# A change to a kernel

A Trainium2 kernel in raw Bass. Each change is traced through the code before it is run; then its result is given, and at the end why.

## The inputs

From the reference program:

~~~python
D_MODEL = 1024
BATCH = 1
SEQ = 512
DEPTH = 2
N_MIXERS = 2
N_A = (DEPTH + 1) // 2
N_B = DEPTH // 2
A_HEADS = 16
A_KV_HEADS = 4
A_GROUP = A_HEADS // A_KV_HEADS
A_HEAD_DIM = 64
A_QKV = A_HEADS * A_HEAD_DIM + 2 * A_KV_HEADS * A_HEAD_DIM
WINDOW = 128
BLK = 128
B_HEADS = 16
Q_LORA = 384
KV_LORA = 256
NOPE_DIM = 64
ROPE_DIM = 32
V_DIM = 64
B_IN = Q_LORA + KV_LORA + ROPE_DIM
ROPE_THETA = 10000.0
D_FF = int(math.ceil(8 * D_MODEL / 3 / 256) * 256)
EPS = 1e-6
NEG = -1e30
kernel_name = "hybrid_swa_sink_alibi_mla_swiglu_encoder"
_drawn_inputs = setup_inputs
def setup_inputs(seed: int = 0) -> dict:
    key = jax.random.key(seed)
    ks = jax.random.split(key, 20)
    def w(k, shape, fan_in):
        return jax.random.normal(k, shape, jnp.float32) * (fan_in ** -0.5)
    def gain(k, shape):
        return 1.0 + 0.02 * jax.random.normal(k, shape, jnp.float32)
    x = jax.random.normal(ks[0], (BATCH, SEQ, D_MODEL), jnp.float32)
    offset = jax.random.randint(ks[1], (BATCH, 1), 0, 1024, dtype=jnp.int32)
    positions = offset + jnp.arange(SEQ, dtype=jnp.int32)[None, :]
    return {
        "x": x,
        "positions": positions,
        "norm_mix": gain(ks[2], (DEPTH, D_MODEL)),
        "norm_ffn": gain(ks[3], (DEPTH, D_MODEL)),
        "a_w_qkv": w(ks[4], (N_A, D_MODEL, A_QKV), D_MODEL),
        "a_sink": 0.5 * jax.random.normal(ks[5], (N_A, A_HEADS), jnp.float32),
        "a_w_o": w(ks[6], (N_A, A_HEADS * A_HEAD_DIM, D_MODEL), A_HEADS * A_HEAD_DIM),
        "b_w_in": w(ks[7], (N_B, D_MODEL, B_IN), D_MODEL),
        "b_g_q": gain(ks[8], (N_B, Q_LORA)),
        "b_g_kv": gain(ks[9], (N_B, KV_LORA)),
        "b_w_uq": w(ks[10], (N_B, Q_LORA, B_HEADS * (NOPE_DIM + ROPE_DIM)), Q_LORA),
        "b_w_ukv": w(ks[11], (N_B, KV_LORA, B_HEADS * (NOPE_DIM + V_DIM)), KV_LORA),
        "b_w_o": w(ks[12], (N_B, B_HEADS * V_DIM, D_MODEL), B_HEADS * V_DIM),
        "ffn_w_gu": w(ks[13], (DEPTH, D_MODEL, 2 * D_FF), D_MODEL),
        "ffn_w_down": w(ks[14], (DEPTH, D_FF, D_MODEL), D_FF),
        "final_norm": gain(ks[15], (D_MODEL,)),
    }
def setup_inputs(seed=0):
    import zlib
    import numpy as np
    out = dict(_drawn_inputs(seed))
    spreads = {}
    factors = {'norm_mix': 5.948,
     'norm_ffn': 2.866,
     'a_sink': 5.193,
     'b_g_q': 8.0,
     'b_g_kv': 8.0,
     'final_norm': 2.86}
    for name, (base, spread) in spreads.items():
        noise = np.random.default_rng([zlib.crc32(name.encode()), seed]).standard_normal(out[name].shape)
        drawn = base * np.exp(spread * noise) if base else spread * noise
        out[name] = __import__('jax').numpy.asarray(drawn.astype(out[name].dtype))
    for name, factor in factors.items():
        out[name] = (out[name] * factor).astype(out[name].dtype)
    return out
~~~

## The kernel

This version passes the check below. Parts that the changes do not touch are left out, as marked.

~~~python
from contextlib import ExitStack
import numpy as np
import concourse.bass as bass
from concourse import mybir
F32 = mybir.dt.float32
F32R = mybir.dt.float32r
I32 = mybir.dt.int32
ALU = mybir.AluOpType
ACT = mybir.ActivationFunctionType
AX_X = mybir.AxisListType.X
P = 128
D = 1024
KD = D // P
T = 512
# ... lines 15 to 18 left out
HD = 64
# ... lines 20 to 24 left out
FB = DFF // P
HALF = FB // 2
# ... lines 27 to 43 left out
U_K, U_WOA = 0, 2
U_FFN0 = U_WOA + KD
U_B = U_FFN0 + C_FFN
U_WOB = U_B + 4 * GROUPS
U_FFN1 = U_WOB + KD
# ... lines 49 to 78 left out
FFN_UNITS = FB - 2
UNITS_0 = HALF - 2
HK, HT = KD // 2, T // 2
QUART = HK * P
RAW_LAYER = FFN_UNITS + 2 * KD
def unit_of(layer, j):
    return FFN_UNITS * layer + j - 2
def raw_unit(layer, j):
    return RAW_LAYER * layer + (j - 2 if j < HALF else j - 2 + KD)
# ... lines 88 to 92 left out
def raw_landed(r):
    return sum(32 if raw_is_unit(i) else 16 for i in range(r % 2, r + 1, 2))
# ... lines 95 to 106 left out
def build(nc, x, positions, norm_mix, norm_ffn, a_w_qkv, a_sink, a_w_o, b_w_in, b_g_q, b_g_kv,
          b_w_uq, b_w_ukv, b_w_o, ffn_w_gu, ffn_w_down, final_norm, out):
    ctx = ExitStack()
    with ctx:
# ... lines 111 to 119 left out
        def region(start, specs):
            tiles, at = [], start
            for name, shape, dtype in specs:
                t, at = tile_at(name, shape, dtype, at)
                tiles.append(t)
            return tiles
# ... lines 126 to 155 left out
        w_start = scratch + scratch_size
# ... lines 157 to 159 left out
        (q_tmp, aq_hi, aq_lo, ks_hi, ks_lo, kx_hi, kx_lo, s_a, apt_hi, apt_lo, av, oa_tmp, oa_sum,
         spare_hi, spare_lo) = \
            region(scratch, [
# ... lines 163 to 171 left out
        (k_f,) = region(scratch + 36 * 1024, [("k_f", [P, 2, T], F32)])
        q_raw0, q_raw1, q_hi0, q_hi1, q_lo0, q_lo1 = region(scratch + 49184, [
# ... lines 174 to 177 left out
        pos_k, pos_q, dist_i = region(ot_start + 16 * 1024, [
            ("pos_k", [P, T], I32), ("pos_q", [P, NT], I32), ("dist_i", [P, NT, 3 * P], I32)])
        pos_r, pos_f, inv_f, ang, turns, turns_hi, half_sin = region(scratch + 44 * 1024, [
            ("pos_r", [P, NT], I32), ("pos_f", [P, NT], F32), ("inv_f", [P, 16], F32), ("ang", [P, NT, 16], F32),
            ("turns", [P, NT, 16], F32), ("turns_hi", [P, NT, 16], F32), ("half_sin", [P, NT, 16], F32)])
        f_hi, f_lo, gate_up, gate_s, t_lo, raw_0, m1_u3 = region(ot_start, [
            ("f_hi", [P, HALF, T], F32R), ("f_lo", [P, HALF, T], F32R),
            ("gate_up", [P, 2, T], F32), ("gate_s", [P, T], F32),
            ("t_lo", [P, 4, HK, HT], F32R), ("raw_0", [P, 4 * QUART], F32), ("m1_u3", [P, T], F32)])
        gate_t, hid = gate_up[:, 0, :], gate_up[:, 1, :]
        (u2_m5,) = region(scratch + 46208, [("u2_m5", [P, T], F32)])
# ... lines 189 to 195 stand in the diff
            ("h_fin", [P, 2, T], F32), ("g_fin", [P, KD, P], F32)])
        (out_n,) = region(x_start, [("out_n", [P, NT, D], F32)])
        bq_hi, bq_lo, bk_hi, bk_lo = region(x_start, [
            ("bq_hi", [P, HG, T], F32R), ("bq_lo", [P, HG, T], F32R),
            ("bk_hi", [P, HG, T], F32R), ("bk_lo", [P, HG, T], F32R)])
        cq_hi, cq_lo, ckv_hi, ckv_lo, q_n, bv, o_tmp, o_sum, s_b, bpt_hi, bpt_lo, rope_a = region(scratch, [
# ... lines 202 to 210 left out
        lat, lat_sq = region(scratch + 54 * 1024, [("lat", [P, NT, B_IN], F32), ("lat_sq", [P, QL], F32)])
# ... lines 212 to 214 left out
        def sem(name):
            return ctx.enter_context(nc.semaphore(name))
# ... lines 217 to 240 left out
        w_ready = sem("w_ready")
# ... lines 242 to 250 left out
        proj_free = sem("proj_free")
# ... lines 252 to 269 left out
        ss_ready = sem("ss_ready")
        st_done = sem("st_done")
# ... lines 272 to 306 left out
        raw_in = [sem(f"raw_in{i}") for i in range(2)]
        xg_ready = sem("xg_ready")
        t13_ready = sem("t13_ready")
        t2_ready = sem("t2_ready")
# ... lines 311 to 318 stand in the diff
        m_read = sem("m_read")
        c_ready = sem("c_ready")
        gate_ready = sem("gate_ready")
        hid_ready = sem("hid_ready")
# ... lines 323 to 330 left out
        def f(ap):
            return ap.bitcast(F32)
# ... lines 333 to 336 left out
            return w if not kv else w.rearrange("p (b c d) -> p b c d", c=2, d=HD)
        def split_part(w, s, cols, kv):
            w = w[s][:, 0:cols]
            return w if not kv else w.rearrange("p (c b d) -> p b c d", c=2, d=HD)
# ... lines 341 to 350 stand in the diff
                self.block_sem, self.block_base = block_sem, block_base
                self.sq, self.ss = tiles
                self.sums, self.o_index = sums, o_index
        K_ORDER = [6, 7, 4, 5, 0, 1, 2, 3]
        LAST = KD - 1
        T_HALVES = (slice(0, T // 2), slice(T // 2, T))
# ... lines 357 to 372 left out
        U_DOWN0 = U_FFN0 + 4 + KD
        U_DOWN1 = U_FFN1 + 4 + KD
        norms = [
            Norm(0, 0, None, None, (None, None), sums_n[:], O_NORM0),
            Norm(1, 2, proj_free, U_WOA, later, banks[4][:, 0:8], O_NORM1),
            Norm(2, 1, proj_free, U_DOWN0, later, banks[0][:, 0:8], None),
# ... lines 379 to 383 left out
        gu_v = [ffn_w_gu[i].rearrange("(k p) (j n) -> p k j n", p=P, n=P) for i in range(2)]
# ... lines 385 to 390 left out
        def _(sp):
            def load(c2, s, src, cols):
                if not (isinstance(c2, int) and c2 == 0):
                    wait(sp, w_ready, 2 * c2 + s - 1)
                dst = w_raw[s][:, 0:src.shape[1] * cols].rearrange("p (k n) -> p k n", n=cols)
                sp.dma_start(dst, src).then_inc(w_in[s], 16)
            xv = x[0].rearrange("(t p) d -> p t d", p=P)
            for half in range(2):
                for t in (2 * half, 2 * half + 1):
                    sp.dma_start(x_n[:, t, :], xv[:, t, :]).then_inc(x_in[t], 16)
                load(0, half, v_v[:, 4 - 4 * half:8 - 4 * half, HEADS * HD:(HEADS + GROUPS) * HD], GROUPS * HD)
            def load_gain(i, g, landed):
                with nc.allow_non_contiguous_dma(reason="gains by partition"):
                    sp.dma_start(gains[:, i, :, 0], g.rearrange("(k p) -> p k", p=P)).then_inc(landed, 16)
            for i in range(2):
                sp.dma_start(q01_raw[i][:].rearrange("p (k n) -> p k n", n=P), qkv_v[:, :, i, :]).then_inc(q01_in[i], 16)
            sp.dma_start(pos_k[:], positions[0].partition_broadcast(P)).then_inc(near_in, 16)
            with nc.allow_non_contiguous_dma(reason="positions by partition"):
                sp.dma_start(pos_q[:], positions[0].rearrange("(t p) -> p t", p=P)).then_inc(near_in, 16)
            sp.dma_start(sink_in[:], a_sink[0].partition_broadcast(P)).then_inc(near_in, 16)
# ... lines 411 to 414 left out
            with nc.allow_non_contiguous_dma(reason="gains by partition"):
                sp.dma_start(g_q[:], b_g_q[0].rearrange("(k p) -> p k", p=P)).then_inc(small_in, 16)
                sp.dma_start(g_kv[:], b_g_kv[0].rearrange("(k p) -> p k", p=P)).then_inc(small_in, 16)
            for m in range(2):
                for src, dst, made, count in ((ks_hi, kx_hi, kp_hi_ready, GROUPS), (ks_lo, kx_lo, ks_ready, 1)):
                    sp.wait_ge(made, count * (m + 1))
                    for half in range(2):
                        there, here = slice((1 - half) * HD, (2 - half) * HD), slice(half * HD, (half + 1) * HD)
                        sp.dma_start(f(dst[there, m, :]), f(src[here, m, :])).then_inc(kx_in[m], 16)
# ... lines 424 to 426 left out
            def load_wo(layer, c0):
                with sp.Fori(0, KD // 2) as i:
                    for s in range(2):
                        load(c0 // 2 + i, s, wo_v[layer][:, :, 2 * i + s, :], P)
            def load_raw(layer, c0, r, cols, *parts):
                if r >= 2:
                    past = r - 2
# ... lines 434 to 440 stand in the diff
                for i, src in enumerate(parts):
                    dst = raw_slot[r % 2][:, i * cols:(i + 1) * cols].rearrange("p (k n) -> p k n", n=P)
                    sp.dma_start(dst, src).then_inc(raw_in[r % 2], 16)
# ... lines 444 to 449 stand in the diff
                load(c0 // 2 + 1, 0, gu_v[layer][:, :, 1, :], P)
                load(c0 // 2 + 1, 1, gu_v[layer][:, :, FB + 1, :], P)
# ... lines 452 to 457 stand in the diff
            load_wo(0, C_WOA)
            sp.wait_ge(w_used, C_WOA + 1)
            with nc.allow_non_contiguous_dma(reason="positions by partition"):
                sp.dma_start(pos_r[:], positions[0].rearrange("(t p) -> p t", p=P)).then_inc(pos_in, 16)
# ... lines 462 to 464 left out
            with sp.Fori(0, GROUPS) as g:
# ... lines 466 to 468 left out
            sp.wait_ge(w_used, C_WOB + 1)
            sp.dma_start(g_fin[:], final_norm.rearrange("(k n) -> k n", n=P).partition_broadcast(P)) \
# ... lines 471 to 473 left out
            for t in range(2):
                sp.wait_ge(out_ready[t], 1)
                sp.dma_start(ov[:, t, :], out_n[:, t, :]).then_inc(out_sent, 16)
            for piece, cols in enumerate(OUT_HALVES):
                for t in (2, 3):
                    sp.wait_ge(out_ready[t % 2], 2 + piece)
                    sp.dma_start(ov[:, t, cols], out_n[:, t, cols]).then_inc(out_sent, 16)
            sp.wait_ge(out_sent, 16 * (2 + 4))
        @block.gpsimd
        def _(pool):
# ... lines 484 to 489 left out
            def sum_squares(n, m, b, first=False):
                wait(pool, sq_ready, n.base + m + 1)
                if first:
                    if n.number > 1:
                        pool.wait_ge(st_done, n.number - 1)
                    pool.tensor_scalar(n.ss[:], n.sq[:, b, :], 1.0, 1.0, ALU.mult, ALU.mult).then_inc(ss_ready, 1)
                else:
                    wait(pool, ss_ready, n.base + m)
                    pool.tensor_tensor(n.ss[:], n.ss[:], n.sq[:, b, :], ALU.add).then_inc(ss_ready, 1)
            pool.memset(sums_n[:], 1.0).then_inc(ss_ready, KD)
# ... lines 500 to 503 left out
            for s in range(2):
# ... lines 505 to 508 left out
                for part in range(2):
                    pool.wait_ge(k_hi_half, 2 + 2 * s + part)
                    half = K_HALVES[s][part]
                    pool.tensor_tensor(w_lo[s][:, half], w_raw[s][:, half], f(w_hi[s][:, half]), ALU.subtract) \
                        .then_inc(w_ready if part else k_lo_half, 1)
# ... lines 514 to 542 left out
            def a_w_lo(c2, s):
                pool.wait_ge(w_hi_ready, 2 * c2 + s + 1)
                pool.wait_ge(w_ready, 2 * c2 + s)
                pool.tensor_tensor(w_lo[s][:, 0:W_COLS], w_raw[s][:, 0:W_COLS], f(w_hi[s][:, 0:W_COLS]), ALU.subtract)                     .then_inc(w_ready, 1)
            def a_last_w_lo(half):
                if half == 0:
                    pool.wait_ge(w_hi_ready, C_WOA + 2)
                    pool.wait_ge(w_ready, C_WOA + 1)
                cols = slice(half * W_COLS // 2, (half + 1) * W_COLS // 2)
                ins = pool.tensor_tensor(w_lo[1][:, cols], w_raw[1][:, cols], f(w_hi[1][:, cols]), ALU.subtract)
                if half:
                    ins.then_inc(w_ready, 1)
# ... lines 555 to 634 left out
            def t_first(n, p):
                layer = n.number // 2
                pool.wait_ge(xg_ready, 4 * layer + p + 1)
                if p or layer:
                    pool.wait_ge(t_ready, 4 * layer + p)
                t = s12[:].rearrange("p (i n) -> p i n", i=4)
                pool.tensor_tensor(t[:, 0, :], m1_u3[:, HT:T], m1_u3[:, 0:HT], ALU.subtract).then_inc(t13_ready, 1)
                pool.tensor_tensor(t[:, 2, :], u2_m5[:, HT:T], m1_u3[:, HT:T], ALU.subtract).then_inc(t13_ready, 1)
# ... lines 643 to 647 left out
                    if m >= 5:
                        t_first(n, m - 5)
            def down_hi(layer, c0, half, m):
                b, r, cols = down_block(c0, half, m), raw_down(layer, half, m), W_DOWN
# ... lines 652 to 682 stand in the diff
            def ffn_half(layer, half, n, mid=None):
                c0 = (C_FFN0, C_FFN1)[layer]
                j0, j1 = HALF * half, HALF * (half + 1)
                if half == 0:
# ... lines 687 to 711 stand in the diff
                        down_hi(layer, c0, half, m + 2)
                    elif half and layer == 0:
                        w_split_hi(C_LAT // 2, m % 2, W_LAT)
                    if m == 3 and mid is not None:
# ... lines 716 to 720 left out
                    else:
                        first = T_HALVES[0]
                        pool.wait_ge(sq_ready, n.base + LAST + 1)
                        pool.wait_ge(ss_ready, n.base + LAST)
                        pool.tensor_tensor(n.ss[:, first], n.ss[:, first], n.sq[:, 1, first], ALU.add).then_inc(ss_ready, 1)
# ... lines 726 to 729 left out
            wo_phase(norms[1], C_WOA)
            ffn_half(0, 0, None, mid=frequencies)
            ffn_half(0, 1, norms[2])
# ... lines 733 to 749 left out
            pool.tensor_tensor(krope, rope_x, rope_y, ALU.add).then_inc(krope_rot, 1)
# ... lines 751 to 780 left out
            def b_w_rest(g, s):
# ... lines 782 to 785 left out
                pool.wait_ge(w_ready, 2 * c2 + s)
                pool.tensor_tensor(split_part(w_lo, s, cols, kv), raw_part(s, cols, kv), f(split_part(w_hi, s, cols, kv)),
                                   ALU.subtract).then_inc(w_ready, 1)
# ... lines 789 to 860 left out
        def _(act):
# ... lines 862 to 913 left out
            def a_q_hi(m):
# ... lines 915 to 917 left out
                act.activation(aq_hi[:, m // 2 % 2, m % 2, :], q_tmp[:, m % 2, :], ACT.Copy).then_inc(q_hi_ready, 1)
            def a_v_hi(t):
# ... lines 920 to 924 left out
                act.activation(av[:, t, :, 0:HD], bank.rearrange("p (g d) -> p g d", g=GROUPS), ACT.Copy,
                               scale=rs_n[:, 2 * t:2 * t + 1]).then_inc(v_hi_ready, 1)
# ... lines 927 to 934 left out
            def a_pt_hi(b, i):
# ... lines 936 to 939 left out
                act.activation(apt_hi[:, b % 2, i, :], banks[3 + unit % 2][:], ACT.Copy).then_inc(pt_hi_ready, 1)
            def a_w_hi(c2, s):
# ... lines 942 to 944 left out
                act.activation(w_hi[s][:, 0:W_COLS], w_raw[s][:, 0:W_COLS], ACT.Copy).then_inc(w_hi_ready, 1)
            def a_o_shift(b):
# ... lines 947 to 950 left out
                act.activation(oa_tmp[HD:P, :], banks[5][0:HD, 2 * P:4 * P], ACT.Copy).then_inc(o_hi_ready, 1)
            oa_sum_q = oa_sum[:].rearrange("p (a q) -> p a q", a=2)
            def a_o_hi(b):
                act.wait_ge(oa_read, b + 1)
                act.activation(ot_hi_q[:, b // NT, :, b % NT, :], oa_sum_q, ACT.Copy).then_inc(oa_rounded, 1)
# ... lines 956 to 1021 left out
            def scaled(n, p):
                q = 4 * (n.number // 2) + p
                if q:
                    act.wait_ge(t4_ready, q)
                act.activation(m1_u3[:], h[:, p, :], ACT.Copy, scale=gains[:, n.gain, p, :])
                act.activation(u2_m5[:], h[:, HK + p, :], ACT.Copy, scale=gains[:, n.gain, HK + p, :]).then_inc(xg_ready, 1)
            def t_high(n, p):
                act.wait_ge(t4_ready, 4 * (n.number // 2) + p + 1)
                act.activation(t_hi[:, :, p, :], s12[:].rearrange("p (i n) -> p i n", i=4), ACT.Copy).then_inc(t_hi_ready, 1)
            def wo_phase(n):
                for m in range(KD):
                    split_x(n, m, m % 2)
                    if m >= 5:
                        t_high(n, m - 5)
# ... lines 1036 to 1049 stand in the diff
                    else:
                        act.wait_ge(w_used, c0 + (3 if g == 0 else 4))
# ... lines 1052 to 1064 stand in the diff
                if j < 2:
                    act.wait_ge(proj_free, (U_FFN0, U_FFN1)[layer] + 1 + j)
                else:
                    act.wait_ge(gate_ready, unit_of(layer, j) + 1)
                act.activation(gate_s[:], gate_t, ACT.Silu).then_inc(silu_ready, 1)
            def f_high(layer, j):
                if j < 2:
                    act.wait_ge(proj_free, (U_FFN0, U_FFN1)[layer] + 3 + j)
                else:
                    act.wait_ge(hid_ready, unit_of(layer, j) + 1)
                act.activation(f_hi[:, j % HALF, :], hid, ACT.Copy).then_inc(f_hi_ready, 1)
# ... lines 1076 to 1107 stand in the diff
                if n is not None:
                    for m in range(KD if n.gain is not None else KD - 2):
                        split_x(n, m, m % 2, h_fin[:, m % 2, :] if n.gain is None else None)
            wo_phase(norms[1])
            ffn_half(0, 0, None)
            act.wait_ge(tab_v, TAB_STEPS)
            act.activation(half_sin[:], ang[:], ACT.Sin, scale=0.5).then_inc(tab_a, 1)
            act.activation(sin_n[:, :, 16:32], ang[:], ACT.Sin).then_inc(tab_a, 1)
            ffn_half(0, 1, norms[2])
            def lat_copy(t):
# ... lines 1118 to 1121 left out
                act.activation(lat[:, t, 0:QL], banks[2 * t][:, 0:QL], ACT.Copy).then_inc(lat_q_ready, 1)
            def lat_square(t):
# ... lines 1124 to 1126 left out
                act.activation(lat_sq[:], lat[:, t, 0:QL], ACT.Square, scale=QL ** -0.5,
                               accum_out=lat_stat[:, 0, t:t + 1]).then_inc(lsq_ready, 1)
            def b_pt_hi(unit, src, dst, scale):
                wait(act, pt_done, unit + 1)
                act.activation(dst, src, ACT.Copy, scale=scale).then_inc(pt_hi_ready, 1)
# ... lines 1132 to 1151 left out
            def b_q_out(g, t):
# ... lines 1153 to 1157 left out
                act.activation(q_n[:, t, :], src[:, 0:HG * QK], ACT.Copy,
                               scale=q_scale[:, t:t + 1]).then_inc(q_out_ready, 1)
# ... lines 1160 to 1165 left out
            def b_q_hi(g, hd):
                u = T_B + B_Q[g][hd]
                act.wait_ge(pt_done, u + 1)
                act.activation(bq_hi[0:QK, hd, :], banks[3 + u % 2][0:QK, :], ACT.Copy).then_inc(pt_hi_ready, 1)
# ... lines 1170 to 1184 left out
            act.activation(krope_t[NOPE:QK, :], banks[0][0:ROPE, :], ACT.Copy).then_inc(krope_copied, 1)
            b_q_out(0, NT - 1)
            act.wait_ge(krope_copied, 1)
            act.activation(bk_hi[NOPE:QK, 0, :], krope_t[NOPE:QK, :], ACT.Copy).then_inc(krope_hi, 1)
            def krope_copy(hd):
                act.activation(bk_hi[NOPE:QK, hd, :], krope_t[NOPE:QK, :], ACT.Copy).then_inc(krope_hi, 1)
# ... lines 1191 to 1197 left out
            def pt_hi(hd, i):
                u = T_B + B_T[hd][i]
                act.wait_ge(pt_done, u + 1)
                act.activation(bpt_hi[:, hd % 2, i, :], banks[3 + u % 2][:], ACT.Copy).then_inc(pt_hi_ready, 1)
            def o_shift(hd):
# ... lines 1203 to 1206 left out
                act.activation(o_tmp[here, :], banks[5][there, :], ACT.Copy).then_inc(o_hi_ready, 1)
            def o_hi(pair):
                act.wait_ge(o_read, 2 * pair + 2)
                act.activation(ot_hi[:, pair, :], o_sum[:], ACT.Copy).then_inc(o_rounded, 1)
# ... lines 1211 to 1351 left out
        def _(pe):
# ... lines 1353 to 1660 left out
            def wo_phase(c0, u0, o_count, early):
# ... lines 1662 to 1666 left out
                pe.wait_ge(w_ready, c0 + 3)
# ... lines 1668 to 1689 left out
            def seven(layer, j):
                u, c0 = unit_of(layer, j), (C_FFN0, C_FFN1)[layer]
                main, side, apart = (banks[3 * (u % 2) + i] for i in range(3))
                if j == 2:
                    pe.wait_ge(proj_free, (U_FFN0, U_FFN1)[layer] + 3)
                if u >= 2:
                    pe.wait_ge(c_ready, 3 * (u - 1))
                def one(o, g, at, xs, start=True):
                    xh, xl = xs
                    for k in range(HK):
                        if g == 3:
                            wh, wl = (t[:, k, at, :] for t in (g3_hi, g3_lo))
                        else:
                            wh, wl = (t[g][:, (at * HK + k) * P:(at * HK + k + 1) * P] for t in (G_HI, G_LO))
                        if start:
                            last = product(o, wh, wl, xh(k), xl(k), k == 0, k == HK - 1)
                        else:
                            last = add_product(o, wh, wl, xh(k), xl(k))
                    last.then_inc(m_done, 1)
                def xs(k0, cols):
                    return tuple((lambda k, t=t: t[:, k0 + k, cols]) for t in (x_hi, x_lo))
                def ts(i):
                    return tuple((lambda k, t=t: t[:, i, k, :]) for t in (t_hi, t_lo))
                early, late = T_HALVES
                pe.wait_ge(g_ready, 4 * u + 1)
                one(main[:, 0:HT], 0, 0, xs(0, early))
                one(apart[:, 0:HT], 0, 1, xs(HK, early))
                if j == 2:
# ... lines 1718 to 1732 stand in the diff
                return last
            def ffn_half(layer, half, n, fin=None):
                c0, u0 = (C_FFN0, C_FFN1)[layer], (U_FFN0, U_FFN1)[layer]
                if n is not None:
                    def part(c, bank, blocks):
                        if blocks[0] == 0:
                            pe.wait_ge(w_ready, c0 + c + 1)
                            pe.wait_ge(proj_free, u0 if bank >= 6 else u0 - 1)
                        for k in blocks:
                            pe.wait_ge(x_ready, n.base + k + 1)
# ... lines 1743 to 1755 left out
                for j in range(HALF * half if half else 2, HALF * (half + 1)):
                    seven(layer, j)
                def down(m):
                    b, f0 = down_block(c0, half, m), FB * layer + HALF * half
                    project(b // 2, m % 2, m % 2, u0 + 4 + KD * half + m - m % 2, f_hi, f_lo, blocks=HALF,
                            ready=(lambda k: (f_ready, f0 + k + 1)) if m == 0 else None)
                def turn(m):
                    s = m % 2
                    pe.wait_ge(proj_free, U_DOWN1 + m + 1)
# ... lines 1765 to 1774 left out
            def last_pair(b, turn):
# ... lines 1776 to 1781 left out
                def sums(dst, tile, ts):
                    for i, t in enumerate(ts):
                        last = pe.matmul(dst[:, 2 * i:2 * i + 2], tile[:, t * P:(t + 1) * P], ones[:],
                                         start=True, stop=True)
                    last.then_inc(st_done, 1)
                def late(half):
                    pe.wait_ge(proj_free, U_DOWN1 + LAST + half + 1)
# ... lines 1789 to 1795 left out
                    if half == 0:
                        pe.wait_ge(ss_ready, norms[4].base + KD)
                        sums(late_sums[0], norms[4].ss, (0, 1))
                    else:
                        pe.wait_ge(sq_ready, norms[4].base + KD + 1)
                        sums(late_sums[1], norms[4].sq[:, 1, :], (2, 3))
                pe.wait_ge(w_ready, b + 1)
                pe.wait_ge(proj_free, U_DOWN1 + LAST - 1)
                block_half(0, range(6))
                turn(LAST - 1)
                block_half(0, range(6, HALF)).then_inc(w_used, 1)
                pe.wait_ge(proj_free, U_DOWN1 + LAST)
                pe.wait_ge(ss_ready, norms[4].base + LAST)
# ... lines 1809 to 1812 left out
                block_half(1, range(5, HALF)).then_inc(w_used, 1)
# ... lines 1814 to 1824 left out
            for c in range(4):
                pe.wait_ge(w_ready, C_LAT + c + 1)
                for t in range(NT):
                    if c == 0 and t == NT - 1:
                        pe.wait_ge(proj_free, U_B)
# ... lines 1830 to 1832 left out
                    for kk in range(2):
                        k = 2 * c + kk
                        if t == 0:
                            pe.wait_ge(x_ready, norms[2].base + k + 1)
# ... lines 1837 to 1849 left out
            def proj_bank(u):
                if u >= 2:
                    by_act, count = B_FREED[u - 2]
                    pe.wait_ge(q_out_ready if by_act else proj_free, count if by_act else U_B + count)
# ... lines 1854 to 2177 left out
        def _(dve):
# ... lines 2179 to 2183 left out
            def w_half_lo(c2, s, cols, part, kv=False):
# ... lines 2185 to 2189 left out
                if kv:
                    raw = w_raw[s][:, 0:cols].rearrange("p (b c d) -> p b c d", c=2, d=HD)[:, :, part, :]
                    hi, lo = (w[s][:, at].rearrange("p (b d) -> p b d", d=HD) for w in (w_hi, w_lo))
                else:
                    raw, hi, lo = w_raw[s][:, at], w_hi[s][:, at], w_lo[s][:, at]
# ... lines 2195 to 2353 left out
            dve.tensor_tensor(spare_lo[:], w_raw[0][:, 0:W_COLS], f(spare_hi[:]), ALU.subtract).then_inc(w_ready, 1)
# ... lines 2355 to 2413 left out
            dve.wait_ge(w_ready, C_WOA + 2)
# ... lines 2415 to 2420 left out
            dve.tensor_tensor(lo, w_raw[0][:, 0:W_COLS], f(hi), ALU.subtract).then_inc(w_ready, 1)
# ... lines 2422 to 2427 left out
            def add_to_h(bank_s, m, used, dst=None):
                wait(dve, w_used, used)
                dst = h[:, m, :] if dst is None else dst
                bank = banks[6 + bank_s] if bank_s is not None else banks[0]
                dve.tensor_tensor(dst, h[:, m, :], bank[:], ALU.add).then_inc(proj_free, 1)
            def t_last(n, p):
# ... lines 2434 to 2442 stand in the diff
                dve.tensor_tensor(t_lo[:, :, p, :], s12[:].rearrange("p (i n) -> p i n", i=4), f(t_hi[:, :, p, :]),
                                  ALU.subtract).then_inc(t_ready, 1)
            def wo_phase(n, c0):
                for m in range(KD):
# ... lines 2447 to 2455 left out
            def down_lo(layer, c0, half, m):
                b, r, cols = down_block(c0, half, m), raw_down(layer, half, m), W_DOWN
                dve.wait_ge(w_hi_ready, b + 1)
                dve.tensor_tensor(w_lo[m % 2][:, 0:cols], raw_slot[r % 2][:, 0:cols], f(w_hi[m % 2][:, 0:cols]),
# ... lines 2460 to 2467 stand in the diff
                dve.wait_ge(m_read, 4 * u + 3)
                dve.wait_ge(silu_ready, FB * layer + j)
                dve.tensor_tensor(gate_t[:, HT:T], u2_m5[:, 0:HT], banks[3 * (u % 2) + 1][:, 0:HT], ALU.add) \
                    .then_inc(c_ready, 1)
            def rest_of_unit(layer, j):
                u = unit_of(layer, j)
                dve.wait_ge(m_read, 4 * u + 4)
                dve.wait_ge(f_ready, FB * layer + j)
                dve.tensor_tensor(hid[:, HT:T], m1_u3[:, HT:T], u2_m5[:, HT:T], ALU.add).then_inc(c_ready, 1)
                dve.tensor_tensor(gate_up[:, :, 0:HT], m1_u3[:].rearrange("p (c n) -> p c n", c=2),
                                  banks[3 * (u % 2) + 2][:].rearrange("p (c n) -> p c n", c=2), ALU.add) \
# ... lines 2479 to 2481 left out
            def hidden(layer, j):
                dve.wait_ge(silu_rs_ready, FB * layer + j + 1)
                if j < 2:
                    dve.wait_ge(w_used, (C_FFN0, C_FFN1)[layer] + 2 * j + 2)
                    if layer or j:
                        dve.wait_ge(f_ready, FB * layer + j)
                    dve.tensor_tensor(hid, banks[(1, 7)[j]][:], gate_s[:], ALU.mult).then_inc(proj_free, 1)
                else:
                    dve.tensor_tensor(hid, hid, gate_s[:], ALU.mult).then_inc(hid_ready, 1)
            def f_low(layer, j):
                dve.wait_ge(f_hi_ready, FB * layer + j + 1)
                dve.tensor_tensor(f_lo[:, j % HALF, :], hid, f(f_hi[:, j % HALF, :]), ALU.subtract).then_inc(f_ready, 1)
            def ffn_half(layer, half, n, mid=None):
                c0 = (C_FFN0, C_FFN1)[layer]
                j0, j1 = HALF * half, HALF * (half + 1)
                def gate(j, bank):
                    dve.wait_ge(w_used, c0 + 2 * j + 1)
                    if layer or j:
                        dve.wait_ge(silu_ready, FB * layer + j)
                    dve.tensor_tensor(gate_t, banks[bank][:], rs_t[:], ALU.mult).then_inc(proj_free, 1)
                if half == 0:
                    first = norms[2 * layer + 1]
                    w_split_lo(c0 // 2 + 1, 0, W_COLS)
                    invert_n(first)
                    w_split_lo(c0 // 2 + 1, 1, W_COLS)
                    t_last(first, 3)
# ... lines 2508 to 2539 stand in the diff
                def turned(m):
                    dve.wait_ge(pt_done, T_FIN + m + 1)
                    dve.tensor_tensor(out_n_v[:, :, m, :], banks[3 + m % 2][:].rearrange("p (t n) -> p t n", t=NT),
# ... lines 2543 to 2545 left out
                for m in range(KD - 2 if final else KD):
                    b = down_block(c0, half, m)
                    if final and m >= 2:
                        dve.wait_ge(pt_done, T_FIN + m - 1)
                        dve.wait_ge(sq_ready, n.base + m - 1)
# ... lines 2551 to 2553 left out
                    elif half and layer == 0:
# ... lines 2555 to 2558 left out
                    elif n is not None:
# ... lines 2560 to 2564 left out
            def last_pair(b, turned):
# ... lines 2566 to 2571 left out
                def add_half(half):
                    dve.wait_ge(w_used, b + 1 + half)
                    dve.tensor_tensor(h_fin[:, 1, T_HALVES[half]], h[:, LAST, T_HALVES[half]],
                                      banks[LAST_BANKS[half]][:, 0:T // 2], ALU.add).then_inc(proj_free, 1)
                def finish(half):
                    c = slice(4 * half, 4 * half + 4)
                    dve.wait_ge(st_done, 5 + half)
# ... lines 2579 to 2581 left out
                    else:
                        dve.scalar_tensor_tensor(ms_n[:, 0, c], late_sums[half], 1.0 / D, ms_n[:, 2, c],
                                                 ALU.mult, ALU.add).then_inc(ms_ready, 1)
# ... lines 2585 to 2598 left out
                dve.wait_ge(sq_ready, norms[4].base + LAST - 2)
# ... lines 2600 to 2602 left out
                dve.wait_ge(sq_ready, norms[4].base + LAST - 1)
                add_half(0)
                dve.wait_ge(st_done, 4)
# ... lines 2606 to 2710 left out
            def b_rotate_q(g, half):
                dve.wait_ge(q_out_ready, 4 * g + 2 * half + 2)
                ts = slice(2 * half, 2 * half + 2)
# ... lines 2714 to 2943 left out
~~~

## The check

Each version is built for the chip and then run in the instruction-level simulator with its race detector on. The run must end, and the outputs must be finite and agree with the reference within bounds. A version can fail by a data race, a semaphore race, a deadlock, NaN or inf, wrong values, a read of memory that it has not written, or a refusal by the build. The simulator fills memory that was never written with NaN and refuses most reads of bytes that still belong to an earlier tile. The race detector takes semaphore waits and drains, with what follows from them, as order. Queue order serves between TensorE's matmuls and transposes, except in the row-tile case below; on another engine it does not order a compute instruction's write after an earlier compute instruction's read, whatever the distance. It also counts as data races, when nothing orders them, two engines on one PSUM bank and 32-partition quadrant, reads included; two matmuls from different row tiles of one tiling mode into one bank and quadrant; and two Pool instructions in which different Q7 cores both read or both write the same 16 partitions, the cores being counted from each operand's start partition. A wait on an engine's compute instruction covers its earlier compute instructions. Most reads of SBUF or PSUM bytes last written under another tensor's name are refused, padding included.

## Change 1, to the kernel above

~~~diff
--- before.py
+++ after.py
@@ -189,7 +189,9 @@
         t_hi, raw_1, s12 = region(scratch + 63488, [
             ("t_hi", [P, 4, HK, HT], F32R), ("raw_1", [P, 4 * QUART], F32), ("s12", [P, 2 * QUART], F32)])
         (s43,) = region(scratch + 48 * 1024, [("s43", [P, 2 * QUART], F32)])
-        g1_hi, g1_lo = region(w_start, [("g1_hi", [P, 2 * QUART], F32R), ("g1_lo", [P, 2 * QUART], F32R)])
+        s_pair = (s43, s12)
+        g1_hi, g1_lo, s_last = region(w_start, [
+            ("g1_hi", [P, 2 * QUART], F32R), ("g1_lo", [P, 2 * QUART], F32R), ("s_last", [P, QUART], F32)])
         raw_slot = (raw_0, raw_1)
         sq1, ss1, h_fin, g_fin = region(scratch + 48 * 1024, [
             ("sq1", [P, 2, T], F32), ("ss1", [P, T], F32),
@@ -311,8 +313,12 @@
         t4_ready = sem("t4_ready")
         t_hi_ready = sem("t_hi_ready")
         t_ready = sem("t_ready")
-        s12_ready = sem("s12_ready")
-        s43_ready = sem("s43_ready")
+        minus_ready = sem("minus_ready")
+        s1_in = sem("s1_in")
+        s3_in = sem("s3_in")
+        s2_in = sem("s2_in")
+        seed_in = sem("seed_in")
+        s4_in = sem("s4_in")
         g_hi_ready = sem("g_hi_ready")
         g_ready = sem("g_ready")
         m_done = sem("m_done")
@@ -341,10 +347,11 @@
         g3_hi, g3_lo = (t[:, 0:HK, HT:T].rearrange("p k (w n) -> p k w n", w=2) for t in (x_hi, x_lo))
         G_HI = (w_hi[0][:, 0:2 * QUART], g1_hi[:], w_hi[1][:, 0:QUART], g3_hi)
         G_LO = (w_lo[0][:, 0:2 * QUART], g1_lo[:], w_lo[1][:, 0:QUART], g3_lo)
-        def group_raw(r, g):
+        def group_raw(u, r, g):
             raw = raw_slot[r % 2]
-            return (raw[:, 0:2 * QUART], s12[:], raw[:, 3 * QUART:4 * QUART],
-                    s43[:].rearrange("p (w k n) -> p k w n", w=2, k=HK))[g]
+            return (raw[:, 0:2 * QUART], raw[:, 2 * QUART:4 * QUART], s_last[:],
+                    s_pair[u % 2][:].rearrange("p (w k n) -> p k w n", w=2, k=HK))[g]
+        GROUPS_DONE = (1, 2, 4, 3)
         class Norm:
             def __init__(self, number, gain, block_sem, block_base, tiles, sums, o_index):
                 self.number, self.gain, self.base = number, gain, KD * number
@@ -434,7 +441,8 @@
                     at = past % RAW_LAYER
                     if raw_is_unit(past):
                         j = at + 2 if at < UNITS_0 else at + 2 - KD
-                        sp.wait_ge(g_ready, 4 * unit_of(past // RAW_LAYER, j) + 4)
+                        sp.wait_ge(g_ready, 4 * unit_of(past // RAW_LAYER, j) + 2)
+                        sp.wait_ge(s3_in, 16 * (unit_of(past // RAW_LAYER, j) + 1))
                     else:
                         half, m = (0, at - UNITS_0) if at < UNITS_0 + KD else (1, at - FFN_UNITS - KD)
                         sp.wait_ge(w_ready, down_block((C_FFN0, C_FFN1)[past // RAW_LAYER], half, m) + 1)
@@ -444,6 +452,14 @@
             def load_ffn(layer, c0):
                 def unit(j):
                     load_raw(layer, c0, raw_unit(layer, j), W_COLS, gu_v[layer][:, :, j, :], gu_v[layer][:, :, FB + j, :])
+                def seed(j):
+                    u = unit_of(layer, j)
+                    if j == 2:
+                        sp.wait_ge(w_ready, c0 + 4)
+                    if u:
+                        sp.wait_ge(g_ready, 4 * u)
+                    dst = s_last[:].rearrange("p (k n) -> p k n", n=P)
+                    sp.dma_start(dst, gu_v[layer][:, HK:KD, j, :]).then_inc(seed_in, 16)
                 load(c0 // 2, 0, gu_v[layer][:, :, 0, :], P)
                 load(c0 // 2, 1, gu_v[layer][:, :, FB, :], P)
                 unit(2)
@@ -452,6 +468,9 @@
                 for half in range(2):
                     for j in range(3 if half == 0 else HALF, HALF * (half + 1)):
                         unit(j)
+                        if half == 0 or j > HALF:
+                            seed(j - 1)
+                    seed(HALF * (half + 1) - 1)
                     for m in range(KD):
                         load_raw(layer, c0, raw_down(layer, half, m), W_DOWN,
                                  down_v[layer][:, half * HALF:(half + 1) * HALF, m, :])
@@ -652,31 +671,25 @@
                 last = unit_of(layer, HALF * (half + 1) - 1)
                 pool.wait_ge(raw_in[r % 2], raw_landed(r))
                 if m < 2:
-                    pool.wait_ge(m_done, 7 * last + (2, 5)[m])
+                    pool.wait_ge(m_done, 7 * last + (2, 6)[m])
                 pool.wait_ge(w_used, b - 1)
                 pool.tensor_scalar(w_hi[m % 2][:, 0:cols], raw_slot[r % 2][:, 0:cols], 1.0, 1.0, ALU.mult, ALU.mult) \
                     .then_inc(w_hi_ready, 1)
-            def sums_12(layer, j):
+            def sums(layer, j):
                 u, r = unit_of(layer, j), raw_unit(layer, j)
-                raw = raw_slot[r % 2]
-                a11, a21, a22 = (raw[:, i * QUART:(i + 1) * QUART] for i in (0, 2, 3))
-                pool.wait_ge(raw_in[r % 2], raw_landed(r))
-                if u:
-                    pool.wait_ge(g_ready, 4 * (u - 1) + 2)
-                if j == 2:
-                    pool.wait_ge(t_ready, 4 * layer + HK)
-                pool.tensor_tensor(s12[:, 0:QUART], a21, a22, ALU.add).then_inc(s12_ready, 1)
-                pool.wait_ge(s12_ready, 2 * u + 1)
-                pool.tensor_tensor(s12[:, QUART:2 * QUART], s12[:, 0:QUART], a11, ALU.subtract).then_inc(s12_ready, 1)
-            def sums_43(layer, j):
-                u, r = unit_of(layer, j), raw_unit(layer, j)
-                raw = raw_slot[r % 2]
-                a11, a12, a21 = (raw[:, i * QUART:(i + 1) * QUART] for i in (0, 1, 2))
-                if u:
-                    pool.wait_ge(g_ready, 4 * (u - 1) + 4)
-                pool.tensor_tensor(s43[:, QUART:2 * QUART], a11, a21, ALU.subtract).then_inc(s43_ready, 1)
-                pool.wait_ge(s12_ready, 2 * u + 2)
-                pool.tensor_tensor(s43[:, 0:QUART], a12, s12[:, QUART:2 * QUART], ALU.subtract).then_inc(s43_ready, 1)
+                a11, a21, a22 = (raw_slot[r % 2][:, i * QUART:(i + 1) * QUART] for i in (0, 2, 3))
+                s3, s2 = (s_pair[u % 2][:, i * QUART:(i + 1) * QUART] for i in range(2))
+                pool.wait_ge(minus_ready, u + 1)
+                pool.dma_start(a21, a22, accum_op=ALU.add).then_inc(s1_in, 16)
+                pool.dma_start(s3, a11, accum_op=ALU.add).then_inc(s3_in, 16)
+            def more_sums(layer, j):
+                u = unit_of(layer, j)
+                s3, s2 = (s_pair[u % 2][:, i * QUART:(i + 1) * QUART] for i in range(2))
+                pool.wait_ge(s3_in, 16 * (u + 1))
+                pool.dma_start(s2, s3, accum_op=ALU.add).then_inc(s2_in, 16)
+                pool.wait_ge(s2_in, 16 * (u + 1))
+                pool.wait_ge(seed_in, 16 * (u + 1))
+                pool.dma_start(s_last[:], s2, accum_op=ALU.add).then_inc(s4_in, 16)
             def scale_gate(layer, j):
                 pool.wait_ge(silu_ready, FB * layer + j + 1)
                 pool.tensor_tensor(gate_s[:], gate_s[:], rs_t[:], ALU.mult).then_inc(silu_rs_ready, 1)
@@ -687,25 +700,21 @@
                     w_split_hi(c0 // 2 + 1, 0, W_COLS)
                     w_split_hi(c0 // 2 + 1, 1, W_COLS)
                     t_first(norms[2 * layer + 1], 3)
-                    sums_12(layer, 2)
-                    sums_43(layer, 2)
+                    sums(layer, 2)
                     scale_gate(layer, 0)
-                    sums_12(layer, 3)
-                    scale_gate(layer, 1)
-                else:
-                    sums_12(layer, j0)
-                    sums_43(layer, j0)
-                    sums_12(layer, j0 + 1)
+                    more_sums(layer, 2)
+                else:
+                    sums(layer, j0)
+                    more_sums(layer, j0)
                 for j in range(j0 if half else 2, j1):
-                    if j > j0 and j > 2:
+                    if j > j0:
                         scale_gate(layer, j - 1)
                     if j + 1 < j1:
-                        sums_43(layer, j + 1)
+                        sums(layer, j + 1)
+                        more_sums(layer, j + 1)
                     else:
                         down_hi(layer, c0, half, 0)
                         down_hi(layer, c0, half, 1)
-                    if j + 2 < j1:
-                        sums_12(layer, j + 2)
                 scale_gate(layer, j1 - 1)
                 for m in range(KD):
                     if m + 2 < KD:
@@ -1036,14 +1045,28 @@
                     if m >= 4:
                         scaled(n, m - 4)
                 rms(n)
+            def minus(layer, j):
+                u, r = unit_of(layer, j), raw_unit(layer, j)
+                act.wait_ge(raw_in[r % 2], raw_landed(r))
+                if j == 2:
+                    act.wait_ge(ss_ready, norms[2 * layer + 1].base + KD + KD)
+                    act.wait_ge(st_done, norms[2 * layer + 1].number)
+                elif j == 3:
+                    act.wait_ge(t_ready, 4 * layer + HK)
+                else:
+                    act.wait_ge(g_ready, 4 * (u - 2) + 3)
+                act.activation(s_pair[u % 2][:], raw_slot[r % 2][:, 2 * QUART:4 * QUART], ACT.Copy, scale=-1.0) \
+                    .then_inc(minus_ready, 1)
             def group_hi(layer, j, g):
                 c0, u, r = (C_FFN0, C_FFN1)[layer], unit_of(layer, j), raw_unit(layer, j)
-                if g in (0, 2):
+                if g == 0:
                     act.wait_ge(raw_in[r % 2], raw_landed(r))
                 elif g == 1:
-                    act.wait_ge(s12_ready, 2 * u + 2)
-                else:
-                    act.wait_ge(s43_ready, 2 * u + 2)
+                    act.wait_ge(s1_in, 16 * (u + 1))
+                elif g == 2:
+                    act.wait_ge(s4_in, 16 * (u + 1))
+                else:
+                    act.wait_ge(s2_in, 16 * (u + 1))
                 if j == 2:
                     if g == 1:
                         act.wait_ge(w_ready, c0 + 4)
@@ -1052,13 +1075,13 @@
                 elif j == HALF and g in (0, 2):
                     act.wait_ge(w_used, c0 + 4 + KD - (1 if g == 0 else 0))
                 else:
-                    act.wait_ge(m_done, 7 * (u - 1) + (2, 4, 5, 7)[g])
-                act.activation(G_HI[g], group_raw(r, g), ACT.Copy).then_inc(g_hi_ready, 1)
+                    act.wait_ge(m_done, 7 * (u - 1) + (2, 4, 6, 7)[g])
+                act.activation(G_HI[g], group_raw(u, r, g), ACT.Copy).then_inc(g_hi_ready, 1)
             def take_product(layer, j, which):
                 u = unit_of(layer, j)
                 if which == 0 and u:
                     act.wait_ge(c_ready, 3 * u)
-                act.wait_ge(m_done, 7 * u + (1, 3, 4, 7)[which])
+                act.wait_ge(m_done, 7 * u + (1, 3, 5, 7)[which])
                 dst = (m1_u3[:, 0:HT], u2_m5[:, HT:T], u2_m5[:, 0:HT], m1_u3[:, HT:T])[which]
                 act.activation(dst, banks[3 * (u % 2) + (0, 1, 0, 0)[which]][:, 0:HT], ACT.Copy).then_inc(m_read, 1)
             def silu(layer, j):
@@ -1076,32 +1099,34 @@
             def ffn_half(layer, half, n):
                 j0, j1 = HALF * half, HALF * (half + 1)
                 if half == 0:
+                    minus(layer, 2)
                     t_high(norms[2 * layer + 1], 3)
                     silu(layer, 0)
+                    f_high(layer, 0)
+                    group_hi(layer, 2, 0)
+                    silu(layer, 1)
                     group_hi(layer, 2, 1)
-                    group_hi(layer, 2, 0)
-                    f_high(layer, 0)
-                    silu(layer, 1)
-                    group_hi(layer, 2, 2)
-                else:
-                    for g in range(3):
-                        group_hi(layer, j0, g)
+                else:
+                    minus(layer, j0)
+                    group_hi(layer, j0, 0)
+                    group_hi(layer, j0, 1)
                 for j in range(j0 if half else 2, j1):
                     if j > 2 and j > j0:
                         take_product(layer, j - 1, 3)
                     group_hi(layer, j, 3)
+                    group_hi(layer, j, 2)
                     take_product(layer, j, 0)
                     if j > 2 and j > j0:
                         silu(layer, j - 1)
                     if j + 1 < j1:
+                        minus(layer, j + 1)
                         group_hi(layer, j + 1, 0)
+                    if j > j0:
+                        f_high(layer, j - 1)
                     take_product(layer, j, 1)
                     take_product(layer, j, 2)
-                    if j > j0:
-                        f_high(layer, j - 1)
                     if j + 1 < j1:
                         group_hi(layer, j + 1, 1)
-                        group_hi(layer, j + 1, 2)
                 take_product(layer, j1 - 1, 3)
                 silu(layer, j1 - 1)
                 f_high(layer, j1 - 1)
@@ -1718,15 +1743,15 @@
                     pe.wait_ge(t_ready, 4 * layer + HK)
                 pe.wait_ge(g_ready, 4 * u + 2)
                 one(side[:, 0:HT], 1, 0, ts(0))
+                one(apart[:, HT:T], 1, 1, ts(3))
+                pe.wait_ge(g_ready, 4 * u + 3)
                 pe.wait_ge(m_read, 4 * u + 1)
-                one(main[:, 0:HT], 1, 1, ts(1), start=False)
-                pe.wait_ge(g_ready, 4 * u + 3)
-                one(apart[:, HT:T], 2, 0, ts(3))
+                one(main[:, 0:HT], 3, 1, ts(1), start=False)
                 pe.wait_ge(g_ready, 4 * u + 4)
                 pe.wait_ge(m_read, 4 * u + 2)
-                one(side[:, 0:HT], 3, 0, xs(HK, late), start=False)
+                one(side[:, 0:HT], 2, 0, xs(HK, late), start=False)
                 pe.wait_ge(m_read, 4 * u + 3)
-                one(main[:, 0:HT], 3, 1, ts(2), start=False)
+                one(main[:, 0:HT], 3, 0, ts(2), start=False)
             def add_product(o, lh, ll, rh, rl):
                 for a, b in ((ll, rh), (lh, rl), (lh, rh)):
                     last = pe.matmul(o, a, b, start=False, stop=False, skip_group_check=True)
@@ -2434,9 +2459,9 @@
                 q = 4 * (n.number // 2) + p
                 t = s12[:].rearrange("p (i n) -> p i n", i=4)
                 dve.wait_ge(t13_ready, 2 * q + 2)
-                dve.tensor_tensor(t[:, 1, :], u2_m5[:, HT:T], t[:, 0, :], ALU.subtract).then_inc(t2_ready, 1)
+                dve.tensor_tensor(t[:, 1, :], t[:, 0, :], u2_m5[:, HT:T], ALU.subtract).then_inc(t2_ready, 1)
                 dve.wait_ge(t2_ready, q + 1)
-                dve.tensor_tensor(t[:, 3, :], u2_m5[:, 0:HT], t[:, 1, :], ALU.subtract).then_inc(t4_ready, 1)
+                dve.tensor_tensor(t[:, 3, :], u2_m5[:, 0:HT], t[:, 1, :], ALU.add).then_inc(t4_ready, 1)
             def t_low(n, p):
                 q = 4 * (n.number // 2) + p
                 dve.wait_ge(t_hi_ready, q + 1)
@@ -2460,8 +2485,8 @@
                                   ALU.subtract).then_inc(w_ready, 1)
             def group_lo(layer, j, g):
                 u, r = unit_of(layer, j), raw_unit(layer, j)
-                dve.wait_ge(g_hi_ready, 4 * u + g + 1)
-                dve.tensor_tensor(G_LO[g], group_raw(r, g), f(G_HI[g]), ALU.subtract).then_inc(g_ready, 1)
+                dve.wait_ge(g_hi_ready, 4 * u + GROUPS_DONE[g])
+                dve.tensor_tensor(G_LO[g], group_raw(u, r, g), f(G_HI[g]), ALU.subtract).then_inc(g_ready, 1)
             def late_gate(layer, j):
                 u = unit_of(layer, j)
                 dve.wait_ge(m_done, 7 * u + 6)
@@ -2508,32 +2533,32 @@
                     take_rs_t(first)
                     gate(0, 0)
                     t_low(first, 3)
-                    gate(1, 6)
                     hidden(layer, 0)
                     f_low(layer, 0)
+                    gate(1, 6)
                     group_lo(layer, 2, 0)
                     group_lo(layer, 2, 1)
-                    group_lo(layer, 2, 2)
-                else:
-                    for g in range(3):
-                        group_lo(layer, j0, g)
+                else:
+                    group_lo(layer, j0, 0)
+                    group_lo(layer, j0, 1)
                 for j in range(j0 if half else 2, j1):
                     if j > 2 and j > j0:
                         rest_of_unit(layer, j - 1)
                     group_lo(layer, j, 3)
+                    group_lo(layer, j, 2)
+                    if j > j0:
+                        hidden(layer, j - 1)
                     if j + 1 < j1:
                         group_lo(layer, j + 1, 0)
                     else:
                         down_lo(layer, c0, half, 0)
                     if j > j0:
-                        hidden(layer, j - 1)
                         f_low(layer, j - 1)
+                    late_gate(layer, j)
                     if j + 1 < j1:
                         group_lo(layer, j + 1, 1)
-                        group_lo(layer, j + 1, 2)
                     else:
                         down_lo(layer, c0, half, 1)
-                    late_gate(layer, j)
                 rest_of_unit(layer, j1 - 1)
                 hidden(layer, j1 - 1)
                 f_low(layer, j1 - 1)
~~~

### Trace

1. The hunks in order.
 - Tiles: `s_pair = (s43, s12)` and a new `s_last` [P, QUART] after `g1_hi`, `g1_lo` from `w_start`.
 - Semaphores: `s12_ready`, `s43_ready` go; `minus_ready`, `s1_in`, `s3_in`, `s2_in`, `seed_in`, `s4_in` come.
 - `group_raw` takes `u`; g1 reads raw[2Q:4Q], g2 `s_last`, g3 `s_pair[u % 2]`; `GROUPS_DONE = (1, 2, 4, 3)`.
 - SP: raw slot reuse waits `g_ready` 4u+2 and `s3_in`; new `seed(j)` loads into `s_last`.
 - Pool: `sums`, `more_sums` use accumulating DMAs; `down_hi` waits `m_done` 7·last + (2, 6).
 - ACT: new `minus`; new group waits, product numbers and order.
 - PE: products reordered, with groups 1 and 3 at other places.
 - DVE: signs in `t_last`; `group_lo` counts; reordered loop.

2. Constants. DFF = 11·256 = 2816, FB = 22, HALF = 11, `FFN_UNITS` = 20, KD = 8, HK = 4, QUART = 512. Units 0..8 are half 0 of layer 0, 9..19 half 1, and layer 1 starts at u = 20. So j = 2 has even u in both layers and uses `s43`; j = 3 uses `s12`.

3. Algebra. Raw holds a11, a12 (gate, k 0..3 and 4..7), a21, a22 (up). `minus` writes (-a21, -a22). The DMAs give a21 <- a21+a22 = S1; s3 <- a11-a21; s2 <- a11-a21-a22 = -S2; `s_last` is seeded with gate k 4..7 = a12 and becomes a12-S2 = S4. S2 has turned its sign, so T2 must turn too: `t_last` now gives t0 - u2 where it gave u2 - t0, and t4 adds where it subtracted. Both signs cancel in the product. This agrees.

4. Group numbering. DVE issues groups 0, 1, then 3, 2 for each unit, and ACT the same. `GROUPS_DONE` gives 3 for g=3 and 4 for g=2, which fits. PE waits `g_ready` 4u+3 before group 3 and 4u+4 before group 2. The product order is g0, g0, g1, g1, g3(at 1), g2, g3(at 0): last reads 2, 4, 6, 7 for groups 0, 1, 2, 3, as `(2, 4, 6, 7)` says.

5. Accumulating DMAs. Could s1 overwrite a21 while `minus` reads it? `pool.wait_ge(minus_ready, u + 1)` comes first. Could a11 or a22 still be read at slot reuse? SP waits `g_ready` 4u+2, which follows the `s1_in` wait of group 1, and `s3_in` 16(u+1). Both close. The Trainium skill's DMA page allows accumulation only from GpSimd, and these are `pool.dma_start`. It also warns that an accumulate beside another access of the same bytes must wait on a semaphore; s2 waits `s3_in`, and s4 waits `s2_in` and `seed_in`.

6. Can two DMAs share a semaphore in flight? s1 of u+1 needs `minus(j+1)`, which ACT issues after `group_hi(j, 2)`, which waited `s4_in` 16(u+1); that covers s2, s3 and the seed of u, and group 1 covered s1. `seed(u)` waits `g_ready` 4u, all of unit u-1. One in flight each.

7. Reuse of `s_pair` for j ≥ 4: `act.wait_ge(g_ready, 4 * (u - 2) + 3)` covers group 3 of u-2, and ACT's own earlier `s4_in` wait covers the s4 read. For j == 3 `s12` also held the t sums; `t_ready` 4·layer+4 covers them.

8. For j == 2 `s43` lies at `scratch + 48 * 1024`, where `sq1` and `ss1` also start. So `minus(layer, 2)` must follow the norm's last use of those. It does this by `act.wait_ge(ss_ready, norms[2 * layer + 1].base + KD + KD)` and a wait on `st_done`. What value is asked? `self.base` is `KD * number`, so norm 1 has base 8 and the wait is for 8+8+8 = 24. In layer 1, norm 3 has base 24 and the wait is for 40.

9. What does `ss_ready` reach by then? `pool.memset(sums_n[:], 1.0).then_inc(ss_ready, KD)` gives 8, standing for norm 0. Each `sum_squares` adds 1. In it, the accumulating step m waits `n.base + m`: for norm 1, m = 1, that is 9 = 8 plus the first step. After m = 7 the count is 16, which is base + KD, not base + 2·KD.

10. Might an unprinted line add 8 more, making 24 right? The later printed waits test this. Norm 2, m = 1, waits 16+1 = 17, which protects its in-place `n.ss` only if norm 1 ended at 16. The final norm: its half-add waits `n.base + LAST` = 39 and adds 1, and PE waits `norms[4].base + KD` = 40 before reading `norms[4].ss`. With eight per norm and five norms, the total is 40. Eight extra would make those waits empty, and the detector does not take Pool queue order for them. So the end of norm 1 is 16. The constant `+ KD + KD` is the end of the next norm.

11. Who could bring the count from 16 to 24? Only norm 2's sums, which Pool issues in `ffn_half(0, 1, norms[2])`. Before that, Pool runs `ffn_half(0, 0, ...)`: `t_first(..., 3)`, then `sums(0, 2)`, whose first line is `pool.wait_ge(minus_ready, u + 1)` = 1. The increment of `minus_ready` is on the ACTIVATE of `minus(0, 2)`, the first call of ACT's `ffn_half(0, 0)`, stuck behind the wait for 24. ACT waits for Pool's norm 2, Pool waits for ACT's `minus`. Both queues are in order.

12. Does anything else free it? DVE in `ffn_half` needs `t_hi_ready` and `silu_ready` from ACT, both issued after `minus`. PE's first unit needs `g_ready` 1, which needs `group_hi(0, 2, 0)`, also later on ACT. Norm 2's squares in turn need the down products. Nothing printed increments `ss_ready` from another engine.

13. Could something fail before that point? `s_last` overlays bytes from `w_start`; the first seed waits `w_ready` c0+4, by which time the first four weight blocks have been split. The tiles under `w_start` are left out, so full disjointness cannot be shown, but no conflict appears. The raw loads for j = 2, 3 keep their earlier places. The `minus` operands are SBUF to SBUF with an immediate scale, legal for ScalarE. DMA operands are fp32 on both sides, without a cast. No build refusal is seen.

14. Weighing: the signs, the group counts and the DMA ordering hold. The `ss_ready` wait of 24 in layer 0 cannot be met, on any schedule, before ACT itself moves. The forecast is a hang at the entry of the first FFN: ACT on `ss_ready` ≥ 24 with the count at 16, and Pool on `minus_ready` ≥ 1. It comes before any FFN value is made, so it is met first.

Verdict before the run: it deadlocks (chance of passing: 5 in 100).

### Result

The version deadlocked.

~~~text
DeadlockException: Deadlock detected!
simulate(): machine quiescent with 6 timeline(s) still parked — deadlock:
  Core 0: ACT waits for PL, PL waits for ACT.
  The program has branches, so an instruction said to be still to come may never run.
  Core 0: ACT is stuck at I-2347 (EventSemaphore, just before kernel.py:1058): ss_ready (Sem159) is 16 and must be >= 24. PL I-1233 (TensorScalarPtr, kernel.py:514) would add 1, but comes 161 instructions after I-974, where PL is stuck; 23 more instructions would add to it.
  Core 0: PL is stuck at I-974 (DMACopy, kernel.py:683): minus_ready (Sem204) is 0 and must be >= 1. ACT I-2348 (Activation, kernel.py:1058) would add 1, but comes 1 instruction after I-2347, where ACT is stuck; 39 more instructions would add to it.
  Core 0: DVE is stuck at I-12997 (TensorTensor, kernel.py:2468): t_hi_ready (Sem202) is 3 and must be >= 4. ACT I-2350 (Activation, kernel.py:1039) would add 1, but comes 2 instructions after I-2347, where ACT is stuck; 4 more instructions would add to it.
  Core 0: SP is stuck at I-249 (EventSemaphore, just before kernel.py:451): g_ready (Sem211) is 0 and must be >= 2. DVE I-13007 (TensorTensor, kernel.py:2489) would add 1, but comes 6 instructions after I-12997, where DVE is stuck; 159 more instructions would add to it.
  Core 0: PE is stuck at I-5581 (EventSemaphore, just before kernel.py:1379): proj_free (Sem140) is 11 and must be >= 13. DVE I-13000 (TensorTensor, kernel.py:2513) would add 1, but comes 2 instructions after I-12997, where DVE is stuck; 63 more instructions would add to it.
~~~

## Trying a fix

Steps 8 to 11 found it: ACT I-2347 wants `ss_ready` 24 at 16, PL I-974 `minus_ready` 1. The repair asks norm's end, `base + KD`. Another slip: `hidden(layer, 0)` now precedes `gate(1, 6)`, swapping their `proj_free` counts; `silu` and `f_high` must follow.

~~~diff
--- before.py
+++ after.py
@@ -1050,5 +1050,5 @@
                 act.wait_ge(raw_in[r % 2], raw_landed(r))
                 if j == 2:
-                    act.wait_ge(ss_ready, norms[2 * layer + 1].base + KD + KD)
+                    act.wait_ge(ss_ready, norms[2 * layer + 1].base + KD)
                     act.wait_ge(st_done, norms[2 * layer + 1].number)
                 elif j == 3:
@@ -1087,5 +1087,5 @@
             def silu(layer, j):
                 if j < 2:
-                    act.wait_ge(proj_free, (U_FFN0, U_FFN1)[layer] + 1 + j)
+                    act.wait_ge(proj_free, (U_FFN0, U_FFN1)[layer] + 1 + 2 * j)
                 else:
                     act.wait_ge(gate_ready, unit_of(layer, j) + 1)
@@ -1093,5 +1093,5 @@
             def f_high(layer, j):
                 if j < 2:
-                    act.wait_ge(proj_free, (U_FFN0, U_FFN1)[layer] + 3 + j)
+                    act.wait_ge(proj_free, (U_FFN0, U_FFN1)[layer] + 2 + 2 * j)
                 else:
                     act.wait_ge(hid_ready, unit_of(layer, j) + 1)
~~~

`ss_ready` 16 and 32 are reached before `minus`. Unpatched, `f_high(0)` would need U+3 from `gate(1, 6)`, which follows `f_low(0)`: a hidden deadlock. Counts now match DVE's order: gate 0, hidden 0, gate 1, hidden 1 give U+1 to U+4. PE's wait for U+3 stays safe, since both banks are free by then. The risk left is `s_last` over left-out tiles at `w_start`, or races among the accumulating DMAs. Chance of passing: 77 in 100.

The patched version passed the check.

The pass confirms the three edited waits together; no run tested the `proj_free` counts alone, so the second deadlock is recounted, not shown. The patched version was not run on a chip. The patch cures the fault and gives up no part of the change. It keeps the `st_done` wait, which the printed layout does not ask for: s43 covers exactly `sq1`, and `ss1` lies past its end. The forecast's doubt about `s_last` and the accumulating DMAs did not come true.

## Why change 1 failed

A wait on a cumulative count can ask only for what the producer reaches without anything that the waiter issues after that wait. Before the change Pool itself wrote s43, behind `pool.wait_ge(t_ready, 4 * layer + HK)`.

A second rule: a count names an event only by its place in the producer's order. With `gate(1, 6)` ahead of `hidden(layer, 0)`, the old `proj_free` waits fitted.

A chip would hang too: the code leaves a wait unsatisfiable, a hang cause the Trainium skill's page on debugging hangs names.

The trace in hindsight. The forecast before the run was right, and steps 9 to 11 decided it. Step 8 is false in "where `sq1` and `ss1` also start": only `sq1` starts there, and `ss1` comes 4096 bytes later, past s43's end. Step 14 is false in "before any FFN value is made": DVE is stuck in `t_low(first, 3)`, which follows `gate(0, 0)`, and `proj_free` at 11 = `U_FFN0` + 1 counts that first gate block. The result settles step 10's doubt about an unprinted extra 8. Step 13 rested partly on left-out tiles under `w_start`; the patched version's pass supports it in the simulator. The trace did not recount `proj_free` against DVE's new order, so it missed the second cycle at `f_high(0)`.

To carry over. When a change adds a wait on a cumulative count or reorders the increments of one, recount the value reached at that point on the producing queue, and recount every older wait on that semaphore against the new order.
